# A change to a kernel

A Trainium2 kernel in raw Bass. Each change is traced through the code before it is run; then its result is given, and at the end why.

## The inputs

From the reference program:

~~~python
D_MODEL = 1024
BATCH = 1
SEQ = 256
DEPTH = 2
N_MIXERS = 2
N_CONV_LAYERS = (DEPTH + 1) // 2
N_ATTN_LAYERS = DEPTH // 2
N_HEADS = 16
HEAD_DIM = D_MODEL // N_HEADS
MOBA_BLOCK = 256
MOBA_TOP_K = 3
Q_CHUNK = 64
CONV_WIDTH = 31
D_FF = 4 * D_MODEL
N_MOD = 6
EPS = 1e-6
GRID_W = 64
CTX_LEN = 256
CHUNK = 128
A_WIDTH = 2 * D_MODEL
A_GROUPS = 8
A_GW = A_WIDTH // A_GROUPS
HEAD_DIM_2 = 64
N_HEADS_2 = D_MODEL // HEAD_DIM_2
N_KV_HEADS = N_HEADS_2 // 4
GQA_GROUP = N_HEADS_2 // N_KV_HEADS
B_WIDTH = N_HEADS_2 * HEAD_DIM_2
KV_WIDTH = N_KV_HEADS * HEAD_DIM_2
WINDOW = 128
ATT_BLOCK = 128
BAND = ATT_BLOCK + 2 * WINDOW
ROPE_AXIS_DIM = HEAD_DIM_2 // 2
ROPE_BASE = 10000.0
LN_EPS = 1e-5
NEG_INF = -1e30
_drawn_inputs = setup_inputs
def setup_inputs(seed=0):
    out = dict(first_inputs(seed))
    for name, value in second_inputs(seed + 1).items():
        if name != "x":
            out[name + "_2"] = value
    return out
def setup_inputs(seed=0):
    import zlib
    import numpy as np
    out = dict(_drawn_inputs(seed))
    spreads = {}
    factors = {'conv_b_in': 8.0,
     'conv_dw_b': 7.645,
     'conv_ln_b': 8.0,
     'conv_b_out': 8.0,
     'attn_q_norm_g': 8.0,
     'attn_k_norm_g': 6.382,
     'ctx_2': 8.0,
     'c_ctx_2': 4.108,
     'ada_b_2': 8.0,
     'ln_b_2': 4.027,
     'a_ln_g_2': 8.0,
     'a_ln_b_2': 8.0,
     'a_b_s_2': 8.0,
     'b_w_in_2': 2.703,
     'b_sink_2': 64.0,
     'b_w_out_2': 2.768}
    for name, (base, spread) in spreads.items():
        noise = np.random.default_rng([zlib.crc32(name.encode()), seed]).standard_normal(out[name].shape)
        drawn = base * np.exp(spread * noise) if base else spread * noise
        out[name] = __import__('jax').numpy.asarray(drawn.astype(out[name].dtype))
    for name, factor in factors.items():
        out[name] = (out[name] * factor).astype(out[name].dtype)
    return out
~~~

## The kernel

This version passes the check below. Parts that the changes do not touch are left out, as marked.

~~~python
import math
from contextlib import ExitStack
import numpy as np
import concourse.bass as bass
from concourse import mybir
P = 128
D = 1024
KT = D // P
T = 256
UC = 256
UNIT = KT * UC
RING = 4
SPLITS = 2
PAIRS = 3
HEADS = 16
# ... lines 16 to 18 left out
SHIFTS = 4
STEPS = 8
# ... lines 21 to 23 left out
ALPHA = math.sqrt(2.0)
EPS = 1e-6
# ... lines 26 to 36 left out
UNITS = []
for j in range(4):
    UNITS += [("conv_a", j), ("conv_g", j)]
CONV_OUT = len(UNITS)
UNITS += [("conv_out", j) for j in range(4)]
MLP0 = len(UNITS)
UNITS += mlp_units(0)
QKV = len(UNITS)
# ... lines 45 to 47 left out
MLP1 = len(UNITS)
# ... lines 49 to 57 left out
MIX_B = len(UNITS)
# ... lines 59 to 62 left out
NW = len(UNITS)
VECTORS = [(block, layer, part) for block, parts in ((1, 6), (2, 3)) for layer in range(2)
           for part in range(parts)]
VEC = {v: i for i, v in enumerate(VECTORS)}
# ... lines 67 to 73 stand in the diff
    37, 39, 41, 42,
    46, 47, 48, 49, 50, 51, 52, 53,
    55, 56, 62, 64,
# ... lines 77 to 84 left out
STREAM = []
WHERE = []
# ... lines 87 to 92 stand in the diff
        _done += 1
    two_rows = [c for c in chunks if VECTORS[c[1]][0] == 2]
    STREAM += [c for c in chunks if VECTORS[c[1]][0] == 1]
    WHERE.append(len(STREAM))
    STREAM.append(("w", s))
# ... lines 98 to 101 left out
NS = len(STREAM)
LAST_CHUNK = {c[1]: n for n, c in enumerate(STREAM) if c[0] == "mod"}
SHIFT_AT = [WHERE[s] + RING for s in (2, 4, 6, 8)]
BLOCK_2 = VEC[2, 0, 0]
COND_2_AT = STREAM.index(("mod", BLOCK_2, 0))
# ... lines 107 to 112 stand in the diff
MOD_DONE = [sum(mod_ops(i) for i in range(vi + 1)) for vi in range(len(VECTORS))]
BY_ACT = {"w1", "q", "k", "v", "a_u", "b_k", "b_v", "b_q"}
WITH_NEXT = {"conv_a"}
UPDATES = {"conv_out": 2, "w2": 2, "wo": 2, "a_out": 4, "b_out": 2}
JOINED = list(range(MLP0, MLP0 + 28)) + [QKV, QKV + 1, QKV + 2, QKV + 4, QKV + 5, QKV + 6] + list(range(MLP1, MLP1 + 6))
# ... lines 118 to 137 left out
XU_B = XU_A + 32
SET = [KT * i for i in range(12)]
# ... lines 140 to 147 stand in the diff
        LAST_UPDATE[_first + j] = (_norm, j)
LN_INDEX = {1: 0, 5: 1, 6: 2, 7: 3}
MEAN_DONE = {1: 2, 5: 7, 6: 8, 7: 11}
STAT_DONE = [1, 3, 4, 5, 6, 9, 10, 12]
LAST_XU = {2: XU_CONV, 3: XU_MLP0 + 24, 4: XU_WO}
COLS = {}
# ... lines 154 to 162 stand in the diff
NCOL = _c
CONST = {}
_c = 0
for _name, _k in (("ident", P), ("ones", P), ("head_ones", P), ("perm", P), ("slopes", 1), ("block", CHANS),
                  ("alibi", 3 * P), ("by_head", KT * HEADS), ("spread", KT * P),
                  ("window", 4 * T), ("cos", T), ("sin", T)):
    CONST[_name] = _c
    _c += _k
NCONST = _c
RESIDENT = CONST["alibi"]
# ... lines 173 to 176 left out
def build(nc, stream, cols_in, cond_in, const_in, x_in, ctx_in, ws_in, bs_in, out):
    with ExitStack() as ctx:
        def sb(name, shape, dt=F32):
            return ctx.enter_context(nc.sbuf_tensor(name, shape, dt))
        def sem(name):
            return ctx.enter_context(nc.semaphore(name))
        raw = sb("raw", [P, RING, UNIT])
        w_hi = sb("w_hi", [P, SPLITS, KT, UC], F32R)
        w_lo = sb("w_lo", [P, SPLITS, KT, UC], F32R)
        X = sb("X", [P, KT, T])
# ... lines 187 to 190 left out
        HT = sb("HT", [P, KT * T])
        cond = sb("cond", [P, 2, D])
        dot = sb("dot", [P, 2, 2, KT])
# ... lines 194 to 198 left out
        col = sb("col", [P, NCOL])
        con = sb("con", [P, RESIDENT])
# ... lines 201 to 206 left out
        mod1 = sb("mod1", [P, 12, KT])
        mod2 = sb("mod2", [P, 6, 2, KT])
        gate_b = sb("gate_b", [P, KT])
        rows = sb("rows", [P, 3, T])
        bst = sb("bst", [P, 4, 4, 6])
# ... lines 212 to 217 stand in the diff
        XH, XL = X_both[:, 0], X_both[:, 1]
        FH, FL = F_both[:, 0], F_both[:, 1]
# ... lines 220 to 225 left out
        head_ones = con[:, CONST["head_ones"]:CONST["head_ones"] + P]
# ... lines 227 to 237 left out
        def cl(name, i=0, n=1):
            return col[:, COLS[name] + i:COLS[name] + i + n]
# ... lines 240 to 257 left out
        H = HT[:, :].rearrange("p (k t) -> p k t", k=KT)
# ... lines 259 to 271 left out
        U4 = [m[:, 0:2 * SHIFTS * REACH].bitcast(F32).rearrange("p (i g x) -> p i g x", i=2, g=SHIFTS)
              for m in (FH, FL)]
        S1 = [m[:, 0:3 * 384].rearrange("p (b n) -> p b n", b=3) for m in (flat, HT)]
        PT1 = [m[:, 1152:1152 + 2 * 384].rearrange("p (b n) -> p b n", b=2) for m in (flat, HT)]
        S2 = [flat[:, 0:3 * 513].rearrange("p (b n) -> p b n", b=3),
# ... lines 277 to 283 stand in the diff
        out_stored = sem("out_stored")
        unit_consumed = sem("unit_consumed")
# ... lines 286 to 295 left out
        mod_step = sem("mod_step")
# ... lines 297 to 302 left out
        rstd_spread = sem("rstd_spread")
# ... lines 304 to 387 left out
        def value_bank(c, t):
            if c % 2:
                return prod[:, 1, 512 * t:512 * (t + 1)] if t < 2 else misc[:, t - 2, :]
            return prod[:, 2 if t < 2 else 0, 512 * (t % 2):512 * (t % 2 + 1)]
        def score_pair(p):
            return prod[:, 0 if p % 2 else 2, :]
        def tiles(w, n):
            return pair(w).rearrange("p (i t) -> p i t", i=2)[:, :, 0:n]
        A_OUT_2 = UNITS.index(("a_out", 1, 0))
# ... lines 397 to 404 stand in the diff
                sp.dma_start(raw[:, n % RING, :], stream[n]).then_inc(slot_loaded[n % RING], 16)
                if n in SHIFT_AT:
                    j = SHIFT_AT.index(n)
                    sp.wait_ge(drained["dve"], DRAINED[2 * j + 1][1])
                    if j >= 2:
                        sp.wait_ge(conv_summed, j - 1)
                    for a in (0, 1):
                        for g in range(SHIFTS):
# ... lines 413 to 420 stand in the diff
                if n == WHERE[MLP1 + RING]:
                    sp.wait_ge(acts_lo, SET[5])
                    sp.dma_start(C[:, :, :], ctx_in).then_inc(ctx_loaded, 16)
                if n == WHERE[MLP0 + 4]:
                    sp.dma_start(WS[:, :, :], ws_in).then_inc(params_loaded, 16)
                if n == WHERE[MLP0 + 8]:
                    sp.dma_start(BS[:, :, :], bs_in).then_inc(params_loaded, 16)
                if n == WHERE[MLP0 + 12]:
                    for dst, name in ((alibi, "alibi"), (by_head, "by_head"), (spread, "spread")):
                        rows_, width = dst.shape
                        sp.dma_start(dst, const_in[0:rows_, CONST[name]:CONST[name] + width])\
                            .then_inc(params_loaded, 16)
                if n == WHERE[MIX_B + 4]:
                    sp.wait_ge(g_lo, 8)
                    sp.dma_start(SM[:, :, :].rearrange("p a b -> p (a b)"),
                                 const_in[:, CONST["window"]:CONST["cos"]]).then_inc(tables_loaded, 16)
                    sp.dma_start(WS[:, 0:4, :].rearrange("p a b -> p (a b)"),
                                 const_in[:, CONST["cos"]:NCONST]).then_inc(tables_loaded, 16)
            for k in range(0, KT, 2):
                sp.wait_ge(h_final, k + 2)
                sp.dma_start(out[:, k:k + 2, :], H[:, k:k + 2, :]).then_inc(out_stored, 16)
            sp.wait_ge(out_stored, 16 * (KT // 2))
        @block.scalar
        def _(act):
            A = nc.scalar.activation
            def split_hi(w):
                n = WHERE[w]
                act.wait_ge(slot_loaded[n % RING], 16 * (n // RING + 1))
                if w >= SPLITS:
                    act.wait_ge(unit_done, w - 4 if w in AHEAD else w - SPLITS + 1)
                A(halves(w)[0].rearrange("p k c -> p (k c)"), raw[:, n % RING, :],
                  ACT.Copy).then_inc(weight_hi, 1)
# ... lines 453 to 464 left out
            def biased_hi(n, s, bias, src=H, c=0, first=None, which=range(KT)):
                first = 8 * n if first is None else first
                for k in which:
                    act.wait_ge(h_scaled, first + k + 1)
                    A(XH[:, k, c:c + T], src[:, k, :], ACT.Identity, bias=bias(k))\
                        .then_inc(acts_hi, 1)
            def modulated_hi(m, src, c, which):
                for k in which:
                    A(XH[:, k, c:c + T], src[:, k, :], ACT.Identity, bias=mod2[:, 0, m, k:k + 1],
                      scale=mod2[:, 1, m, k:k + 1]).then_inc(acts_hi, 1)
# ... lines 475 to 483 left out
            def conv_copy(j):
                act.wait_ge(conv_summed, j + 1)
                for i in range(2):
                    A(CV[:, 2 * j + i, :], conv_bank(j)[:, i, :], ACT.Identity,
                      bias=cl("conv_dw_b", 2 * j + i)).then_inc(conv_copied, 1)
# ... lines 489 to 510 left out
            def drain(w):
# ... lines 512 to 598 left out
                elif kind == "b_z":
                    j = u[1]
                    if j >= 2:
                        act.wait_ge(drained["dve"], DRAINED[UNITS.index(("b_z", j - 2))][1])
# ... lines 603 to 607 left out
                if n in (2, 3, 4):
                    squares(n, X, H, lambda k: act.wait_ge(x_updated, LAST_XU[n] + k + 1),
# ... lines 610 to 645 left out
            def attention_2(a, b):
                for p in range(a, b):
                    if p == 2:
                        roped_tiles_hi(4, 5)
                    if p < HEADS:
                        b = p % 3
                        for off in range(2):
                            act.wait_ge(pair_max, 2 * p + off + 1)
                            act.wait_ge(sink_set, 2 * p + off + 1)
                            A(S2[off][:, b, :], S2[off][:, b, :], ACT.Exp, bias=sm[:, b, off:off + 1],
                              scale=-1.0, accum_out=sm[:, b, 2 + off:3 + off]).then_inc(pair_exp, 1)
# ... lines 657 to 662 left out
                    if p >= 6 and p % 2 == 0:
                        k = (p - 6) // 2
                        act.wait_ge(o_gated, k + 1)
                        A(XH[:, k, 0:T], H[:, k, :], ACT.Copy).then_inc(acts_hi, 1)
            def boundary(n):
                if n in (MLP0, QKV, MLP1):
                    i, s, shift = {MLP0: (2, 2, 3), QKV: (3, 3, 6), MLP1: (4, 5, 9)}[n]
# ... lines 670 to 677 stand in the diff
                    squares(1, CV, H, lambda k: act.wait_ge(centred, k + 1))
                    rstd(1)
                    for k in range(KT + 2):
                        if k < KT:
                            act.wait_ge(h_scaled, 8 + k + 1)
                            A(TS[:, k, :], H[:, k, :], ACT.Sigmoid, bias=cl("conv_ln_b", k))\
                                .then_inc(silu_sigmoid, 1)
                        if k >= 2:
                            act.wait_ge(silu_done, k - 1)
                            A(XH[:, k - 2, 0:T], TS[:, k - 2, :], ACT.Copy).then_inc(acts_hi, 1)
                elif n == WO:
                    attention_1(2, KT + 5)
                elif n == MIX_A:
                    act.wait_ge(row_sums, 1)
                    act.wait_ge(f_lo, 32)
                    A(RSB, misc[:, :, :].rearrange("p a (b c) -> p (a b) c", c=P), ACT.Copy)\
                        .then_inc(row_copied, 1)
                    act.wait_ge(acts_lo, SET[8])
                    A(X[:, :, :], X[:, :, :], ACT.Copy, scale=ALPHA).then_inc(x_scaled, 1)
                elif n == MIX_B:
                    squares(5, X, H, lambda k: act.wait_ge(centred, 8 + k + 1))
                    rstd(5)
                    biased_hi(5, 8, lambda k: shift3[:, 0, k:k + 1], H, 0, 56)
                elif n == B_OUT:
                    attention_2(2, HEADS + 5)
# ... lines 703 to 714 stand in the diff
                    gelu_values(s - 2, (0, 1, 2))
                if s == WO + 1:
# ... lines 717 to 719 left out
                if s == CONV_OUT + 1:
                    shift_copies(3)
                if s < NW and s not in AHEAD:
                    split_hi(s)
                if s + 2 in AHEAD:
# ... lines 725 to 732 stand in the diff
                    drain(s - 3)
                if s >= 2 and s - 2 not in JOINED and s - 1 != A_OUT_2 and UNITS[s - 2][0] != "conv_g":
# ... lines 735 to 739 left out
                if s == COND_2_UNIT - 3:
                    act.wait_ge(cond_loaded, 32)
                    A(cond_t, cond_2, ACT.Sigmoid).then_inc(cond_sigmoid, 1)
# ... lines 743 to 746 left out
                if s in (MIX_B + 7, MIX_B + 8):
                    for k in range(4 * (s - (MIX_B + 7)), 4 * (s - (MIX_B + 6))):
                        act.wait_ge(x_restored, k + 1)
                        A(X[:, k, :], X[:, k, :], ACT.Identity, bias=beta_x[:, k:k + 1],
                          scale=ALPHA).then_inc(x_scaled, 1)
# ... lines 752 to 754 left out
                if 0 <= s - CTX_AT < 4:
                    act.wait_ge(mod_step, MOD_DONE[VEC[2, 0, 1]])
                    act.wait_ge(ctx_loaded, 16)
                    modulated_hi(1, C, T, (2 * (s - CTX_AT), 2 * (s - CTX_AT) + 1))
                if s == CTX_AT + 4:
                    act.wait_ge(acts_lo, SET[7])
                    A(C[:, :, :], C[:, :, :], ACT.Copy, scale=ALPHA).then_inc(x_scaled, 1)
                    act.wait_ge(unit_done, UNITS.index(("w1", 1, 3, 3)) + 1)
# ... lines 763 to 768 left out
            squares(7, X, H, lambda k: act.wait_ge(centred, 24 + k + 1))
            rstd(7)
            for k in range(KT):
                act.wait_ge(h_scaled, 72 + k + 1)
                A(H[:, k, :], H[:, k, :], ACT.Identity, bias=cl("ln_b_2", 8 + k)).then_inc(h_final, 1)
        @block.gpsimd
        def _(pool):
            scale = nc.gpsimd.tensor_scalar
# ... lines 777 to 781 left out
            pool.wait_ge(params_loaded, 32)
            scale(neg_sink[:, :], cl("sink", 0, HEADS), -1.0, None, ALU.mult).then_inc(sink_negated, 1)
            for p in range(KT):
                pool.wait_ge(alibi_inverse, p + 1)
                for t, (a, c) in enumerate(((0, P), (P, 3 * P))):
                    m = S1[1][:, p % 3, a:c]
                    scale(m, m, sm[:, p % 3, 10 + t:11 + t], None, ALU.mult).then_inc(alibi_scaled_pool, 1)
            pool.wait_ge(acts_lo, SET[10])
            pool.wait_ge(mod_step, MOD_DONE[-1])
            for p in range(3):
                set_sink(p)
            for p in range(HEADS):
                pool.wait_ge(pair_inverse, p + 1)
                m = S2[1][:, p % 3, 0:512]
                scale(m, m, sm[:, p % 3, 5:6], None, ALU.mult).then_inc(scaled_pool, 1)
# ... lines 797 to 799 left out
        def _(dve):
            vec = nc.vector
            stt, ts, tt = vec.scalar_tensor_tensor, vec.tensor_scalar, vec.tensor_tensor
            count = {"x": 0, "mod": 0, "dots": 0}
            def split_lo(w):
                n = WHERE[w]
                hi, lo = halves(w)
                dve.wait_ge(weight_hi, w if w in AHEAD else w + 2 if w + 1 in AHEAD else w + 1)
                ins = tt(lo.rearrange("p k c -> p (k c)"), raw[:, n % RING, :],
                         hi.rearrange("p k c -> p (k c)").bitcast(F32), ALU.subtract)
                if w in AHEAD:
                    assert WHERE[w] == WHERE[w - 1] + 1
                    ins.then_inc(ahead_split, 1)
                    dve.wait_ge(ahead_split, sorted(AHEAD).index(w) + 1)
                else:
                    ins.then_inc(unit_consumed, 2 if w + 1 in AHEAD else 1)
            def silu_cond(part, dst, c, t):
                dve.wait_ge(cond_sigmoid, part)
                tt(dst, t, c, ALU.mult).then_inc(cond_ready, 1)
                dve.wait_ge(cond_ready, part)
            def dots(n, pieces=(0, 1)):
                _, vi, quarter = STREAM[n]
                block_no = VECTORS[vi][0]
                dve.wait_ge(slot_loaded[n % RING], 16 * (n // RING + 1))
                got = dot[:, vi % 2]
                if quarter == 0 and vi >= 2 and 0 in pieces:
                    dve.wait_ge(mod_step, MOD_DONE[vi - 2])
                for i in pieces:
                    k = 2 * quarter + i
                    w = raw[:, n % RING, i * D:(i + 1) * D]
                    if block_no == 2:
                        vec.tensor_tensor_reduce(scrap, w, cond[:, 0, :], 1.0, 0.0, ALU.mult, ALU.add,
                                                 got[:, 0, k:k + 1]).then_inc(dot_done, 1)
                        dve.wait_ge(dot_done, count_dots())
                        ins = vec.tensor_tensor_reduce(w, w, cond[:, 1, :], 1.0, 0.0, ALU.mult, ALU.add,
                                                       got[:, 1, k:k + 1])
                    else:
                        ins = vec.tensor_tensor_reduce(w, w, cond[:, 0, :], 1.0, 0.0, ALU.mult, ALU.add,
# ... lines 838 to 844 stand in the diff
                return count["dots"]
# ... lines 846 to 851 stand in the diff
                if block_no == 1:
                    got = dot[:, vi % 2, 0, :]
                    m = mod1[:, 6 * layer + part, :]
                    b = cl("ada_b", 8 * (6 * layer + part), 8)
                    if part in (1, 4):
                        step(stt(out=m, in0=got, scalar=1.0, in1=b, op0=ALU.add, op1=ALU.add))
                        dve.wait_ge(mod_step, count["mod"])
# ... lines 859 to 861 left out
                    if layer == 0 and part == 2:
                        dve.wait_ge(mod_step, count["mod"])
                        step(tt(gate_b[:, :], m, cl("conv_b_out", 0, 8), ALU.mult))
                else:
# ... lines 866 to 870 left out
                    if (layer, part) == (1, 1):
                        dve.wait_ge(mod_step, count["mod"])
# ... lines 873 to 876 left out
                        dve.wait_ge(mod_step, count["mod"])
# ... lines 878 to 880 left out
            def update_x(ins_of):
                if count["x"] >= 1:
                    dve.wait_ge(x_updated, max(1, count["x"] - 7))
                ins_of().then_inc(x_updated, 1)
                count["x"] += 1
            def centre(n, src):
# ... lines 887 to 889 left out
                ts(mu, bank[:, T:2 * T], 1.0 / D, None, ALU.mult).then_inc(mean_ready, 1)
                dve.wait_ge(mean_ready, m + 1)
                for k in range(KT):
                    tt(src[:, k, :], src[:, k, :], mu, ALU.subtract).then_inc(centred, 1)
            def variance(n, eps):
                _, var, _, bank = stat_rows(n)
                dve.wait_ge(stat_done, STAT_DONE[n])
                if n in BY_TOKEN:
                    var, bank = token_rs[:, :], misc[:, :, 0]
                else:
                    bank = bank[:, 0:T]
                ts(var, bank, 1.0 / D, eps, ALU.mult, ALU.add).then_inc(var_prep, 1)
# ... lines 902 to 907 stand in the diff
                tt(DG[j], block_mask.unsqueeze(1).broadcast_to([P, DIAGS, CHANS]),
                   taps.unsqueeze(2).broadcast_to([P, DIAGS, CHANS]), ALU.mult).then_inc(diag_ready, 1)
            def scale_tile(n, k, src, dst, gain):
                stt(out=dst[:, k, :], in0=src[:, k, :], scalar=gain(k),
                    in1=misc[:, 0, T:2 * T] if n in BY_TOKEN else stat_rows(n)[2], op0=ALU.mult, op1=ALU.mult).then_inc(h_scaled, 1)
# ... lines 913 to 919 stand in the diff
                    if k >= a + 1:
                        dve.wait_ge(acts_hi, SET[s] + k)
                        stt(out=XL[:, k - 1, c:c + T], in0=dst[:, k - 1, :], scalar=bias(k - 1),
                            in1=XH[:, k - 1, c:c + T].bitcast(F32), op0=ALU.add, op1=ALU.subtract)\
                            .then_inc(acts_lo, 1)
            def modulate_and_split(s, m, src, c, first, a):
                for k in range(a, a + 3):
                    if k < a + 2:
                        ts(H[:, k, :], src[:, k, :], mod2[:, 1, m, k:k + 1],
                           mod2[:, 0, m, k:k + 1], ALU.mult, ALU.add).then_inc(h_scaled, 1)
# ... lines 930 to 934 left out
            def join(w):
# ... lines 936 to 941 left out
                tt(dst, tiles(w, T), dst, ALU.add).then_inc(drained["sum"], 1)
            def drain(w):
# ... lines 944 to 966 left out
                elif kind == "w1":
# ... lines 968 to 971 left out
                    tt(fl, ei, fh.bitcast(F32), ALU.subtract).then_inc(f_lo, 1)
                elif kind in ("w2", "wo", "b_out"):
                    gate = {"w2": (1, u[1], 5), "wo": (1, 1, 2), "b_out": (2, 1, 2)}[kind]
                    dve.wait_ge(mod_step, MOD_DONE[VEC[gate]])
                    j = u[-1]
                    for i in range(2):
# ... lines 978 to 980 left out
                        elif w in LAST and i == 0:
                            dve.wait_ge(half_done, LAST.index(w) + 1)
# ... lines 983 to 1097 left out
            def mix_values(j):
# ... lines 1099 to 1114 left out
                tt(g, g, SM[:, :, :].rearrange("p i t -> p (i t)"), ALU.mult).then_inc(g_dve, 1)
            def mix_gates(j, w):
# ... lines 1117 to 1119 left out
                ts(TZ, TZ, 0.5, 0.5, ALU.mult, ALU.add).then_inc(g_dve, 1)
                dve.wait_ge(g_dve, n + 6)
                tt(TZ, pair(w), TZ, ALU.mult).then_inc(drained["dve"], 1)
                dve.wait_ge(drained["dve"], DRAINED[w][1])
                tt(g, g, TZ, ALU.mult).then_inc(g_dve, 1)
# ... lines 1125 to 1129 left out
            def attention_1(a, b):
                dve.wait_ge(params_loaded, 112)
# ... lines 1132 to 1158 left out
            def attention_2(a, b):
                dve.wait_ge(sink_negated, 1)
                for p in range(a, b):
# ... lines 1162 to 1181 left out
                    if p >= 5 and p % 2 == 1:
                        k = (p - 5) // 2
                        dve.wait_ge(pair_out, 2 * (k + 1))
                        tt(H[:, k, :], misc[:, k % 2, 0:T], SZ[:, k, :], ALU.mult).then_inc(o_gated, 1)
                    if p >= 6 and p % 2 == 0:
                        k = (p - 6) // 2
                        dve.wait_ge(acts_hi, SET[10] + k + 1)
# ... lines 1189 to 1199 stand in the diff
                    centre(1, CV)
                    variance(1, EPS)
                    dve.wait_ge(rstd_ready, 2)
                    for k in range(KT + 3):
                        if k < KT:
                            scale_tile(1, k, CV, H, lambda k: cl("conv_ln_g", k))
                        if 1 <= k < KT + 1:
                            i = k - 1
                            dve.wait_ge(silu_sigmoid, i + 1)
                            stt(out=TS[:, i, :], in0=H[:, i, :], scalar=cl("conv_ln_b", i),
                                in1=TS[:, i, :], op0=ALU.add, op1=ALU.mult).then_inc(silu_done, 1)
                        if k >= 3:
                            i = k - 3
                            dve.wait_ge(acts_hi, SET[1] + i + 1)
                            tt(XL[:, i, 0:T], TS[:, i, :], XH[:, i, 0:T].bitcast(F32),
                               ALU.subtract).then_inc(acts_lo, 1)
                elif n == WO:
                    attention_1(2, KT + 6)
                elif n == MIX_B:
                    centre(5, X)
                    variance(5, LN_EPS)
                    scale_and_split(5, 8, X, H, lambda k: gain3[:, 0, k:k + 1],
                                    lambda k: shift3[:, 0, k:k + 1])
                elif n == B_OUT:
                    attention_2(2, HEADS + 5)
            vec.memset(U[:, :, 0:PAD], 0.0).then_inc(padded, 1)
# ... lines 1226 to 1235 stand in the diff
                if s == WO + 1:
                    attention_1(0, 2)
                if s == B_OUT + 1:
                    attention_2(0, 2)
                if s < NW:
# ... lines 1241 to 1256 stand in the diff
                    drain(s - 3)
                if s >= 2 and not early and (s - 2 not in JOINED or UNITS[s - 2][0] != "w1"):
# ... lines 1259 to 1265 left out
                if s == COND_2_UNIT - 1:
                    dve.wait_ge(mod_step, MOD_DONE[BLOCK_2 - 1])
# ... lines 1268 to 1280 left out
                if s > 1 and s - 1 in FIRST_OF_SET:
                    dve.wait_ge(mod_step, max(1, count["mod"]))
                    dve.wait_ge(unit_done, s - 1)
                    boundary(s - 1)
                if 0 <= s - CTX_AT < 4:
                    dve.wait_ge(mod_step, MOD_DONE[VEC[2, 0, 1]])
                    dve.wait_ge(ctx_loaded, 16)
                    modulate_and_split(6, 1, C, T, 40, 2 * (s - CTX_AT))
                if 0 <= s - (CTX_AT + 4) < 4:
                    j = s - (CTX_AT + 4)
                    dve.wait_ge(x_updated, XU_A - 8 + 2 * (j + 1))
                    dve.wait_ge(unit_done, UNITS.index(("w1", 1, 3, 3)) + 1)
# ... lines 1293 to 1297 left out
                scale_tile(7, k, X, H, lambda k: cl("ln_g_2", 8 + k))
        @block.tensor
        def _(pe):
            mm = nc.tensor.matmul
# ... lines 1302 to 1308 left out
            def sum_squares(n, src, which=range(KT)):
                sum_tiles(1 if n == 6 else 0, 0, src,
                          lambda k: pe.wait_ge(sq_ready, 8 * n + k + 1), which)
            def early_sums(n, j):
                which = (2 * j, 2 * j + 1)
                if n == 5:
                    for m, src in enumerate((X, C)):
                        sum_tiles(m, T, src,
                                  lambda k: pe.wait_ge(x_updated, XU_A + 16 + 4 * (j + 1)), which)
                elif n == 7:
                    pe.wait_ge(o_gated, KT)
                    sum_tiles(0, T, X, lambda k: pe.wait_ge(x_updated, XU_B + k + 1), which)
                else:
                    for k in which:
                        pe.wait_ge(sq_ready, 8 * n + k + 1)
                        for b in range(2):
                            ins = mm(misc[:, b, 0:1], H[:, k, P * b:P * (b + 1)], ones[:, 0:1],
# ... lines 1326 to 1331 stand in the diff
            def spread_rstd(n):
                pe.wait_ge(rstd_ready, n + 1)
                for b in range(2):
                    ins = mm(misc[:, 0, T + P * b:T + P * (b + 1)], token_rs[:, b:b + 1].broadcast_to([P, P]),
                             ident, start=True, stop=True)
                ins.then_inc(rstd_spread, 1)
            def conv(j):
                pe.wait_ge(diag_ready, j + 1)
                pe.wait_ge(u_shifted[j % 2], 16 * SHIFTS * SHIFTS * (j // 2 + 1))
# ... lines 1341 to 1352 left out
            def three(out, lhs_hi, lhs_lo, rhs_hi, rhs_lo, start, stop):
                mm(out, lhs_hi, rhs_hi, start=start, stop=False)
                mm(out, lhs_hi, rhs_lo, start=False, stop=False)
                return mm(out, lhs_lo, rhs_hi, start=False, stop=stop)
            def joined(out, lhs_hi, lhs_lo, rhs, start, stop):
                mm(out.rearrange("p (h t) -> p h t", h=2), lhs_hi, rhs, start=start, stop=stop)
                return mm(out[:, 0:T], lhs_lo, rhs[:, 0, :], start=False, stop=stop, skip_group_check=True)
# ... lines 1360 to 1366 stand in the diff
                        n = 14
                    pe.wait_ge(drained[who], n)
# ... lines 1369 to 1371 left out
                    pe.wait_ge(acts_lo, SET[10])
                keep_busy(w, KEEP_BUSY.get(w, 0))
# ... lines 1374 to 1381 stand in the diff
                if kind == "a_v":
                    c, h = u[1] // 2, u[1] % 2
# ... lines 1384 to 1388 left out
                    for t, k in order:
                        if h == 0 and k == 0:
                            if c >= 2:
                                pe.wait_ge(drained["value"], 4 * (c - 2) + value_order(c - 2).index(t) + 1)
# ... lines 1393 to 1415 left out
                else:
# ... lines 1417 to 1427 left out
                    order = [(i, k) for i in range(2) for k in range(KT)]
                    if s is not None or u[-1] == 0:
# ... lines 1430 to 1435 stand in the diff
                        if w in JOINED:
                            ins = joined(tiles(w, 2 * T)[:, i, :], wh[:, k, P * i:P * (i + 1)],
                                         wl[:, k, P * i:P * (i + 1)], both[:, :, k, 0:T], k == 0, k == KT - 1)
# ... lines 1439 to 1445 left out
            def after(w):
                kind = UNITS[w][0]
                if w == QKV + 4:
                    pe.wait_ge(params_loaded, 112)
                    pe.wait_ge(drained["act"], ACT_DONE[QKV + 3])
# ... lines 1451 to 1466 left out
                if w == QKV + 8:
                    pe.wait_ge(drained["act"], ACT_DONE[QKV + 7])
# ... lines 1469 to 1495 left out
                if kind == "b_z":
                    j = UNITS[w][1]
                    if j == 0:
                        pe.wait_ge(drained["act"], ACT_DONE[MIX_B + 3])
# ... lines 1500 to 1503 left out
                    if j == 2:
                        pe.wait_ge(drained["act"], ACT_DONE[UNITS.index(("b_k", 0))])
# ... lines 1506 to 1594 left out
            def boundary(n):
                if n in (MLP0, QKV, MLP1):
                    for j in (2, 3):
                        early_sums({MLP0: 2, QKV: 3, MLP1: 4}[n], j)
                elif n == CONV_OUT:
                    conv(2)
                    conv_sums(1)
                    conv(3)
                    conv_sums(2)
                    conv_sums(3)
                    sum_squares(1, H)
                elif n == WO:
# ... lines 1607 to 1612 stand in the diff
                elif n == MIX_B:
                    for j in (2, 3):
                        early_sums(5, j)
                    sum_squares(5, H)
# ... lines 1617 to 1623 stand in the diff
                unit(w)
                if w == MIX_B + 1:
                    sum_squares(6, H2)
# ... lines 1627 to 1637 left out
def _unit(w, r0, c0):
    return w[r0:r0 + D, c0:c0 + UC].reshape(KT, P, UC).transpose(1, 0, 2).reshape(P, UNIT)
# ... lines 1640 to 1649 left out
    A = 2 * D
# ... lines 1651 to 1672 left out
def _stream(f):
    weights = list(_units(f))
    out = np.empty((NS, P, UNIT), np.float32)
    for n, s in enumerate(STREAM):
        if s[0] == "w":
            out[n] = weights[s[1]]
        else:
# ... lines 1680 to 1686 stand in the diff
def _params(f):
    parts = {
        "ada_b": f["ada_b"],
# ... lines 1690 to 1696 stand in the diff
        c = _columns(v)
        out[:, COLS[name]:COLS[name] + c.shape[1]] = c
    taps = np.zeros((STEPS * SHIFTS, D), np.float32)
    taps[1:] = f["conv_dw"][0]
# ... lines 1701 to 1742 left out
def kernel(**inputs):
# ... lines 1744 to 1758 left out
    args = [nc.dram_tensor(k, a.shape, F32, kind="ExternalInput").ap() for k, a in arrays.items()]
    args.append(nc.dram_tensor("out_features", (P, KT, T), F32, kind="ExternalOutput").ap())
# ... lines 1761 to 1764 left out
~~~

## The check

Each version is built for the chip and then run in the instruction-level simulator with its race detector on. The run must end, and the outputs must be finite and agree with the reference within bounds. A version can fail by a data race, a semaphore race, a deadlock, NaN or inf, wrong values, a read of memory that it has not written, or a refusal by the build. The simulator fills memory that was never written with NaN and refuses most reads of bytes that still belong to an earlier tile. The race detector takes semaphore waits and drains, with what follows from them, as order. Queue order serves between TensorE's matmuls and transposes, except in the row-tile case below; on another engine it does not order a compute instruction's write after an earlier compute instruction's read, whatever the distance. It also counts as data races, when nothing orders them, two engines on one PSUM bank and 32-partition quadrant, reads included; two matmuls from different row tiles of one tiling mode into one bank and quadrant; and two Pool instructions in which different Q7 cores both read or both write the same 16 partitions, the cores being counted from each operand's start partition. A wait on an engine's compute instruction covers its earlier compute instructions. Most reads of SBUF or PSUM bytes last written under another tensor's name are refused, padding included.

## Change 1, to the kernel above

~~~diff
--- before.py
+++ after.py
@@ -67,7 +67,7 @@
 MOD_BEFORE = [0] * NW
 MOD_BEFORE[0] = 8
 for s in (
-    3, 3, 5, 6, 8, 8, 9, 9,
+    2, 4, 5, 6, 8, 8, 9, 9,
     9, 9, 10, 11,
     14, 15, 17, 19,
     21, 23, 25, 27, 29, 31, 33, 35,
@@ -87,6 +87,12 @@
 BESIDE = {}
 _done = 0
 for s in range(NW):
+    if s == 0:
+        STREAM += [("mod", 1, 0), ("mod", 0, 0), ("w", 0)]
+        WHERE.append(2)
+        STREAM += [("mod", part, q) for q in (1, 2, 3) for part in (1, 0)]
+        _done = 8
+        continue
     chunks = []
     for _ in range(MOD_BEFORE[s]):
         chunks.append(("mod", _done // 4, _done % 4))
@@ -107,6 +113,8 @@
 COND_2_UNIT = STREAM[COND_2_AT - 1][1]
 def mod_ops(vi):
     block, layer, part = VECTORS[vi]
+    if vi < 2:
+        return 4 * (vi + 1)
     if block == 2:
         return 8 if (layer, part) == (1, 1) else 2
     return 2 if part in (1, 4) or (layer == 0 and part == 2) else 1
@@ -140,8 +148,8 @@
 FIRST_OF_SET = {0: 0, CONV_OUT: 1, MLP0: 2, QKV: 3, WO: 4, MLP1: 5, MIX_A: 7, MIX_B: 8, B_OUT: 10}
 AHEAD = {MLP0 + 1: 1, QKV + 1: 0, MLP1 + 1: 1}
 LAST = [MLP0 - 1, QKV - 1, MLP1 - 1]
-KEEP_BUSY = {0: 6, CONV_OUT: 16, MLP0: 2, QKV: 2, MLP1: 2, MIX_B: 8}
-BY_TOKEN = (2, 3, 4)
+KEEP_BUSY = {CONV_OUT: 16, MLP0: 2, QKV: 2, MLP1: 2, MIX_B: 8}
+BY_TOKEN = (0, 2, 3, 4)
 LAST_UPDATE = {}
 for _first, _norm in ((CONV_OUT, 2), (QKV - 4, 3), (WO, 4), (MIX_B - 4, 5), (B_OUT, 7)):
     for j in range(4):
@@ -154,9 +162,9 @@
 _c = 0
 for _name, _k in (
     ("ada_b", 96), ("ada_b_2", 48), ("mix_g", 16), ("mlp_g", 16),
-    ("conv_b_in", 16), ("conv_dw", STEPS * SHIFTS * KT), ("conv_dw_b", 8), ("conv_ln_g", 8), ("conv_ln_b", 8),
+    ("conv_b_in", 16), ("conv_dw_b", 8), ("conv_ln_g", 8), ("conv_ln_b", 8),
     ("conv_b_out", 8), ("qn_g", 1), ("kn_g", 1), ("ln_g_2", 16), ("ln_b_2", 16), ("a_ln_g", 16),
-    ("a_ln_b", 16), ("sink", HEADS),
+    ("a_ln_b", 16), ("sink", HEADS), ("c", KT), ("conv_dw", STEPS * SHIFTS * KT),
 ):
     COLS[_name] = _c
     _c += _k
@@ -212,6 +220,7 @@
         mv = sb("mv", [P, 4, 2])
         vr = sb("vr", [P, 4])
         token_rs = sb("token_rs", [P, 2])
+        c_col = sb("c_col", [P, 2, KT])
         sm = sb("sm", [P, 3, 12])
         prod = ctx.enter_context(nc.psum_tensor("prod", [P, PAIRS, 1024], F32))
         misc = ctx.enter_context(nc.psum_tensor("misc", [P, 2, 512], F32))
@@ -277,7 +286,11 @@
               cond[:, :, :].rearrange("p b n -> p (b n)")[:, 0:3 * 513].rearrange("p (b n) -> p b n", b=3)]
         PT2 = V[:, 6144:8192].rearrange("p (o b n) -> p o b n", o=2, b=2)
         params_loaded = sem("params_loaded")
+        late_loaded = sem("late_loaded")
         x_loaded = sem("x_loaded")
+        col_sigmoid = sem("col_sigmoid")
+        col_ready = sem("col_ready")
+        shift_summed = sem("shift_summed")
         ctx_loaded = sem("ctx_loaded")
         tables_loaded = sem("tables_loaded")
         slot_loaded = [sem(f"slot_loaded{r}") for r in range(RING)]
@@ -397,8 +410,9 @@
         @block.sync
         def _(sp):
             sp.dma_start(cond[:, 0, :], cond_in[:, 0, :]).then_inc(cond_loaded, 16)
-            sp.dma_start(col[:, :], cols_in).then_inc(params_loaded, 16)
-            sp.dma_start(con[:, :], const_in[:, 0:RESIDENT]).then_inc(params_loaded, 16)
+            early_cols, early_con = COLS["conv_dw"], CONST["head_ones"]
+            sp.dma_start(col[:, 0:early_cols], cols_in[:, 0:early_cols]).then_inc(params_loaded, 16)
+            sp.dma_start(con[:, 0:early_con], const_in[:, 0:early_con]).then_inc(params_loaded, 16)
             for n in range(NS):
                 if n >= RING:
                     sp.wait_ge(unit_consumed, n - RING + 1)
@@ -413,8 +427,11 @@
                             sp.dma_start(U4[j % 2][CHANS * a:CHANS * (a + 1), :, g, :],
                                          U[CHANS * g:CHANS * (g + 1), 2 * j:2 * j + 2, a:a + REACH])\
                                 .then_inc(u_shifted[j % 2], 16)
-                if n == 1:
+                if n == 0:
                     sp.dma_start(X[:, :, :], x_in).then_inc(x_loaded, 16)
+                if n == 8:
+                    sp.dma_start(col[:, early_cols:], cols_in[:, early_cols:]).then_inc(late_loaded, 16)
+                    sp.dma_start(con[:, early_con:], const_in[:, early_con:RESIDENT]).then_inc(late_loaded, 16)
                 if n == WHERE[MLP0 + 20]:
                     sp.wait_ge(acts_lo, SET[2])
                     sp.dma_start(cond_2, cond_in[:, 1:3, :]).then_inc(cond_loaded, 16)
@@ -670,8 +687,6 @@
                     rstd(i)
                     act.wait_ge(unit_done, n)
                     biased_hi(i, s, lambda k: mod1[:, shift, k:k + 1])
-                elif n == 0:
-                    biased_hi(0, 0, lambda k: mod1[:, 0, k:k + 1])
                 elif n == CONV_OUT:
                     conv_copy(2)
                     conv_copy(3)
@@ -703,12 +718,17 @@
             act.wait_ge(cond_loaded, 16)
             A(cond_t[:, 0, :], cond[:, 0, :], ACT.Sigmoid).then_inc(cond_sigmoid, 1)
             act.wait_ge(params_loaded, 32)
+            A(c_col[:, 0, :], cl("c", 0, KT), ACT.Sigmoid).then_inc(col_sigmoid, 1)
             A(beta_x[:, :], cl("ln_b_2", 0, 8), ACT.Copy, scale=ALPHA).then_inc(beta_ready, 1)
             act.wait_ge(beta_ready, 1)
             act.wait_ge(x_loaded, 16)
             squares(0, X, H, lambda k: None)
             rstd(0)
-            for s in range(NW + 2):
+            split_hi(0)
+            biased_hi(0, 0, lambda k: mod1[:, 0, k:k + 1], which=range(6))
+            split_hi(1)
+            biased_hi(0, 0, lambda k: mod1[:, 0, k:k + 1], which=range(6, KT))
+            for s in range(2, NW + 2):
                 if s - 1 == A_OUT_2 or s >= 2 and UNITS[s - 2][0] == "conv_g":
                     drain(s - 2)
                 if s >= 2 and UNITS[s - 2][0] == "a_v" and UNITS[s - 2][1] % 2:
@@ -725,8 +745,6 @@
                     split_hi(s + 2)
                 if s + 1 in AHEAD:
                     nc.scalar.preload_act_table(ACT.Sqrt)
-                if s == 0:
-                    boundary(0)
                 if s - 2 in JOINED:
                     copy_block(s - 2)
                 if s - 3 in JOINED and UNITS[s - 3][0] != "w2":
@@ -838,7 +856,7 @@
                                                        got[:, 0, k:k + 1])
                     if i == 1:
                         ins.then_inc(unit_consumed, 1)
-                if n == LAST_CHUNK[vi] and 1 in pieces:
+                if vi >= 2 and n == LAST_CHUNK[vi] and 1 in pieces:
                     finish_vector(vi)
             def count_dots():
                 count["dots"] += 1
@@ -846,6 +864,22 @@
             def step(ins):
                 ins.then_inc(mod_step, 1)
                 count["mod"] += 1
+            def finish_gain(q, n):
+                dve.wait_ge(unit_consumed, n + 1)
+                m = mod1[:, 1, 2 * q:2 * q + 2]
+                step(stt(out=m, in0=dot[:, 1, 0, 2 * q:2 * q + 2], scalar=1.0,
+                         in1=cl("ada_b", KT + 2 * q, 2), op0=ALU.add, op1=ALU.add))
+                dve.wait_ge(mod_step, count["mod"])
+                step(tt(m, m, cl("mix_g", 2 * q, 2), ALU.mult))
+            def finish_shift(q):
+                dve.wait_ge(shift_summed, q + 1)
+                for i in range(2):
+                    k = 2 * q + i
+                    ins = tt(mod1[:, 0, k:k + 1], prod[:, 2, k:k + 1], cl("ada_b", k), ALU.add)
+                    if i == 0:
+                        step(ins)
+                    else:
+                        ins.then_inc(unit_consumed, 1)
             def finish_vector(vi):
                 block_no, layer, part = VECTORS[vi]
                 dve.wait_ge(unit_consumed, LAST_CHUNK[vi] + 1)
@@ -902,6 +936,8 @@
                 dve.wait_ge(var_prep, 2 * n + 1)
                 vec.reciprocal(var, var).then_inc(var_prep, 1)
             def build_blocks(j):
+                if j == 0:
+                    dve.wait_ge(late_loaded, 32)
                 if j == 3:
                     dve.wait_ge(conv_summed, 1)
                 taps = cl("conv_dw", DIAGS * j, DIAGS)
@@ -913,7 +949,7 @@
             def scale_and_split(n, s, src, dst, gain, bias, c=0, a=0, b=KT):
                 dve.wait_ge(rstd_ready, n + 1)
                 if n in BY_TOKEN:
-                    dve.wait_ge(rstd_spread, n - 1)
+                    dve.wait_ge(rstd_spread, n if n else 1)
                 for k in range(a, b + 1):
                     if k < b:
                         scale_tile(n, k, src, dst, gain)
@@ -1189,11 +1225,10 @@
                         tt(XL[:, k, 0:T], H[:, k, :], XH[:, k, 0:T].bitcast(F32), ALU.subtract)\
                             .then_inc(acts_lo, 1)
             def boundary(n):
-                if n in (0, MLP0, QKV, MLP1):
-                    i, s, scale, shift = {0: (0, 0, 1, 0), MLP0: (2, 2, 4, 3), QKV: (3, 3, 7, 6),
+                if n in (MLP0, QKV, MLP1):
+                    i, s, scale, shift = {MLP0: (2, 2, 4, 3), QKV: (3, 3, 7, 6),
                                           MLP1: (4, 5, 10, 9)}[n]
-                    if n:
-                        variance(i, EPS)
+                    variance(i, EPS)
                     scale_and_split(i, s, X, H, lambda k: mod1[:, scale, k:k + 1],
                                     lambda k: mod1[:, shift, k:k + 1])
                 elif n == CONV_OUT:
@@ -1226,10 +1261,25 @@
             dve.wait_ge(padded, 1)
             silu_cond(1, cond[:, 0, :], cond[:, 0, :], cond_t[:, 0, :])
             dve.wait_ge(params_loaded, 32)
+            dve.wait_ge(col_sigmoid, 1)
+            tt(c_col[:, 1, :], c_col[:, 0, :], cl("c", 0, KT), ALU.mult).then_inc(col_ready, 1)
             tt(gqk[:, :], cl("qn_g"), cl("kn_g"), ALU.mult).then_inc(gqk_ready, 1)
             dve.wait_ge(gqk_ready, 1)
-            at = 0
-            for s in range(NW + 2):
+            for q in range(4):
+                gain_at, shift_at = STREAM.index(("mod", 1, q)), STREAM.index(("mod", 0, q))
+                dots(gain_at)
+                finish_gain(q, gain_at)
+                if q == 0:
+                    variance(0, EPS)
+                finish_shift(q)
+                if q == 0:
+                    split_lo(0)
+                dve.wait_ge(mod_step, count["mod"])
+                dve.wait_ge(unit_consumed, shift_at + 1)
+                scale_and_split(0, 0, X, H, lambda k: mod1[:, 1, k:k + 1],
+                                lambda k: mod1[:, 0, k:k + 1], a=2 * q, b=2 * q + 2)
+            at = shift_at + 1
+            for s in range(1, NW + 2):
                 early = s - 1 == A_OUT_2 or s > 1 and (s - 1 in FIRST_OF_SET or UNITS[s - 2][0] == "conv_g")
                 if early:
                     drain(s - 2)
@@ -1241,16 +1291,11 @@
                     while at < WHERE[s]:
                         dots(at)
                         at += 1
-                        if at == 5:
-                            variance(0, EPS)
                     if s in BESIDE:
                         dots(BESIDE[s], (0,))
                     if s not in AHEAD:
                         split_lo(s)
                     at += 2 if s in BESIDE else 1
-                if s == 0:
-                    dve.wait_ge(mod_step, count["mod"])
-                    boundary(0)
                 if s - 2 in JOINED:
                     join(s - 2)
                 if s - 3 in JOINED and UNITS[s - 3][0] == "w1":
@@ -1326,6 +1371,16 @@
                                      start=(k == 0), stop=(k == KT - 1), skip_group_check=True)
                     if k == KT - 1:
                         ins.then_inc(stat_done, 1)
+            def shift_chunk(q):
+                n = STREAM.index(("mod", 0, q))
+                pe.wait_ge(col_ready, 1)
+                pe.wait_ge(slot_loaded[n % RING], 16 * (n // RING + 1))
+                for i in range(2):
+                    for k in range(KT):
+                        c = UC * k + P * i
+                        ins = mm(prod[:, 2, 2 * q + i:2 * q + i + 1], raw[:, n % RING, c:c + P],
+                                 c_col[:, 1, k:k + 1], start=(k == 0), stop=(k == KT - 1))
+                ins.then_inc(shift_summed, 1)
             def keep_busy(w, count):
                 for _ in range(count):
                     mm(tiles(w, T)[:, 0, :], ones, con[:, 0:T], start=True, stop=True)
@@ -1360,7 +1415,7 @@
             def unit(w):
                 u = UNITS[w]
                 kind = u[0]
-                pe.wait_ge(unit_consumed, WHERE[w] + 1 if w else WHERE[w] - 1)
+                pe.wait_ge(unit_consumed, WHERE[w] + 1)
                 if w >= PAIRS and kind != "a_v":
                     who, n = DRAINED[w - PAIRS]
                     if UNITS[w - PAIRS] == ("a_v", 5):
@@ -1374,8 +1429,6 @@
                 if w in (MLP0, QKV, MLP1):
                     spread_rstd({MLP0: 2, QKV: 3, MLP1: 4}[w])
                     keep_busy(w, 3)
-                if w == 0:
-                    pe.wait_ge(unit_consumed, WHERE[0] + 1)
                 def ready(k):
                     if s is not None:
                         pe.wait_ge(acts_lo, SET[s] + k + 1)
@@ -1430,6 +1483,8 @@
                         order = [(i, k) for k in range(KT) for i in range(2)]
                     for i, k in order:
                         if i == 0:
+                            if w == 0 and k in (2, 4):
+                                shift_chunk(k // 2 + 1)
                             ready(k)
                         if kind == "a_out" and u[2] == 0 and (i, k) == (0, 6):
                             pe.wait_ge(g_lo, 4 * (u[1] + 1))
@@ -1607,6 +1662,7 @@
                     attention_1(2, KT + 4)
                 elif n == MIX_A:
                     pe.wait_ge(params_loaded, 112)
+                    pe.wait_ge(late_loaded, 32)
                     for g in range(2):
                         ins = mm(misc[:, g, :], ones, WS[:, 4 * g:4 * (g + 1), :], start=True, stop=True)
                     ins.then_inc(row_sums, 1)
@@ -1617,7 +1673,11 @@
                 elif n == B_OUT:
                     attention_2(2, HEADS + 3)
             pe.wait_ge(params_loaded, 32)
-            sum_squares(0, H)
+            for j in range(4):
+                early_sums(0, j)
+            spread_rstd(0)
+            shift_chunk(0)
+            shift_chunk(1)
             for w in range(NW):
                 if w in FIRST_OF_SET:
                     boundary(w)
@@ -1680,7 +1740,7 @@
             block, layer, part = VECTORS[s[1]]
             w = f["ada_w" if block == 1 else "ada_w_2"][layer]
             c0 = D * part + 2 * P * s[2]
-            out[n] = w[:, c0:c0 + 2 * P].T.reshape(2, P, D).transpose(1, 0, 2).reshape(P, UNIT)
+            out[n] = _unit(w, 0, c0) if s[1] == 0 else w[:, c0:c0 + 2 * P].T.reshape(2, P, D).transpose(1, 0, 2).reshape(P, UNIT)
     return out
 def _columns(v):
     return v.reshape(-1, P).T
@@ -1690,7 +1750,7 @@
         "ada_b_2": f["ada_b_2"], "mix_g": f["mix_norm_g"], "mlp_g": f["mlp_norm_g"],
         "conv_b_in": f["conv_b_in"], "conv_dw_b": f["conv_dw_b"],
         "conv_ln_g": f["conv_ln_g"], "conv_ln_b": f["conv_ln_b"], "conv_b_out": f["conv_b_out"],
-        "ln_g_2": f["ln_g_2"], "ln_b_2": f["ln_b_2"], "a_ln_g": f["a_ln_g_2"], "a_ln_b": f["a_ln_b_2"],
+        "c": f["c"][0], "ln_g_2": f["ln_g_2"], "ln_b_2": f["ln_b_2"], "a_ln_g": f["a_ln_g_2"], "a_ln_b": f["a_ln_b_2"],
     }
     out = np.empty((P, NCOL), np.float32)
     for name, v in parts.items():
~~~

### Trace

1. Diff, in order:
 - `MOD_BEFORE` list: `3, 3` becomes `2, 4`.
 - `STREAM` prologue written by hand for s == 0, with gain (vi 1) and shift (vi 0) chunks interleaved.
 - `mod_ops` gives 4 and 8 for vi 0 and 1.
 - `KEEP_BUSY` loses 0, `BY_TOKEN` gains 0.
 - `COLS` gains `c`, and `conv_dw` moves last.
 - New buffer `c_col`; new semaphores `late_loaded`, `col_sigmoid`, `col_ready`, `shift_summed`.
 - SP splits the `col`/`con` loads and moves the `x_in` load to n == 0.
 - ACT: `boundary(0)` removed, the opening unrolled.
 - DVE: `finish_gain`, `finish_shift`, a four-trip opening, `build_blocks` wait, `rstd_spread` threshold.
 - PE: `shift_chunk` into `prod[:, 2, 0:8]`, its calls, and the `unit` wait on `unit_consumed`.
 - Host: vi 0 chunks laid out by `_unit`; `c` added to the columns.

2. Stream positions. n=0 gain q0, n=1 shift q0, n=2 weight 0, n=3/4 gain/shift q1, n=5/6 q2, n=7/8 q3, n=9 weight 1. `WHERE[0]` is 2, and MOD_BEFORE[1] is 0, so `WHERE[1]` is 9. DVE leaves its opening with `at = shift_at + 1` = 9 and starts at s=1, which agrees.

3. `unit_consumed`. Gain q0 raises it to 1, shift q0 to 2, `split_lo(0)` to 3. The next trips give 4/5, 6/7, 8/9. Each value n+1 is reached by the release of chunk n, all on DVE. `finish_gain` waits n+1 (1, 4, 6, 8), `shift_at + 1` is 2, 5, 7, 9, and PE waits 3 for unit 0. The SP wait n-3 frees slot n%4 only after its reader: for a shift chunk the PE read is covered because DVE waited on `shift_summed`. No slot is overwritten early.

4. `mod_step`. Each trip makes two gain steps and one shift step, 3 × 4 = 12. `mod_ops` totals 4 + 8 = 12, and `MOD_DONE[1]` is 12. `finish_vector` is skipped for vi < 2. The second column of a shift increments `unit_consumed` instead, and DVE waits that before `scale_and_split`; ACT's bias reads follow through `h_scaled`. The parameters agree.

5. Could the opening deadlock? ACT does `split_hi(0)` (n=2), six bias copies, then `split_hi(1)`, which needs n=9 in slot 1, hence `unit_consumed` >= 6, reached by gain q2. The copies for k=4,5 need trip q2, which needs shift n=6, loaded after `unit_consumed` >= 3. PE calls `shift_chunk(2)` before `ready(2)` and `shift_chunk(3)` before `ready(4)`; n=8 needs 5, available after trip q1. Trip q3 needs ACT past `split_hi(1)`, already possible. No cycle.

6. Norm 0. `early_sums(0, j)` takes the token branch: `sq_ready` 1..8 and one `stat_done` at k=7, matching `STAT_DONE[0]` = 1. `spread_rstd(0)` waits `rstd_ready` 1 and raises `rstd_spread` to 1; norms 2, 3, 4 then give 2, 3, 4, matching `n if n else 1`. PE's reads of H precede that increment, so DVE's overwrite of H by `scale_tile` is ordered.

7. Parameters. The early parts cover `ident` and `ones`, 256 columns of `con`. `params_loaded` still totals 2+2+3 DMAs = 112. `conv_dw` and the mask are read behind `late_loaded` 32, and PE's conv follows through `diag_ready`. `c_col` is written by ACT (index 0), read by DVE after `col_sigmoid`, written (index 1) by DVE, and read by PE after `col_ready`. Bytes are all written before being read.

8. Values of `shift_chunk`. The `_unit` layout places row-tile k, columns c, at `UC*k + c`; `raw[:, slot, UC*k + P*i : +P]` as lhsT against a `[P,1]` column gives the shift for feature tile 2q+i, in column 2q+i. `finish_shift` reads column k = 2q+i with `cl("ada_b", k)`. Groups run one after another, k=0 with start, so clearing bits of the bank does not change finished data. Values are right if no access collides.

9. The PSUM bank. `prod` is `[P, 3, 1024]` fp32, so pair 2 is two 2 KiB banks and columns 0..7 all lie in its first bank. Every `shift_chunk(q)` writes there over all four quadrants, and `finish_shift(q)` reads there with `tt(mod1[:, 0, k:k + 1], prod[:, 2, k:k + 1], ...)` on DVE. What orders the write of `shift_chunk(1)` after the read of `finish_shift(0)`?
 - PE's opening issues `shift_chunk(0)` and `shift_chunk(1)` back to back. The second waits only `col_ready` >= 1 and `slot_loaded[0]` >= 32, which is chunk n=4.
 - SP issues n=4 after `unit_consumed` >= 1. That value comes from the dots of gain q0, issued on DVE before `finish_shift(0)`.
 - The read in `finish_shift(0)` is published first by `mod_step` 3 and `unit_consumed` 2. Neither is in the chain to `slot_loaded[0]` = 32.
 So the second chunk's matmuls may run while DVE reads columns 0 and 1. Different columns do not help: the Trainium skill's PSUM page says engines must be kept apart by bank and quadrant, that a different address still collides, and that nothing arbitrates.

10. The middle trip has the same shape. `shift_chunk(2)` sits before `ready(2)`, after `ready(1)`, so `acts_lo` >= 2 orders only trip q0. Its chunk n=6 was loaded after `unit_consumed` >= 3, from `split_lo(0)`. DVE's `finish_shift(1)` read publishes 5. So that pair is open as well. For `shift_chunk(3)`, `ready(3)` gives `acts_lo` >= 4 (trip q1), and n=8 gives 5; the read of `finish_shift(2)` publishes 7, again open.

11. Other users of the bank: unit 0 writes pair 0. Unit 2, if in pair 2, comes after unit 0's `ready(7)`, which follows `finish_shift(3)`; that use is ordered.

12. Weighing: counters, layout, ring and progress agree. The unordered PE write against the DVE read in the first bank of `prod` pair 2 occurs on three of the four trips, and no semaphore chain covers it, so an order-based detector should report it early. The forecast is a data race as a PSUM bank conflict, first between `shift_chunk(1)` and `finish_shift(0)`.

Verdict before the run: it fails with a data race (chance of passing: 7 in 100).

### Result

The version failed with a data race.

~~~text
PsumBankConflict: PSUM bank conflict (core 0): DVE READ(prod) and the earlier PE WRITE(prod) both use PSUM bank 4, partitions 0-31, and nothing orders them: the earlier instruction is PE instruction #43 and engine DVE is only synchronized with PE instructions through #34.
Prior Instruction I-4565 :  PE Matmult out=[dt.float32@prod_set+2051:[[3072, 128], [1, 1]]] in=[dt.float32@c_col_set+8:[[16, 128], [1, 1]], dt.float32@raw_set+128:[[8192, 128], [1, 128]]] start_tensor_calc=True stop_tensor_calc=False tile_size=(128, 128) tile_position=(0, 0) 
Current Instruction I-2323 : DVE TensorTensor wait:S[shift_summed]>=1 out=[dt.float32@mod1_set:[[96, 128], [1, 1]]] in=[dt.float32@prod_set+2048:[[3072, 128], [1, 1]], dt.float32@col_set:[[570, 128], [1, 1]]] op=AluOpType.add  update:S[mod_step]++1
~~~

## Trying a fix

Step 9 found it: column 3 (prod_set+2051, slot 0 of raw) is the write of shift_chunk(1), PE #43; column 0 (prod_set+2048) is the read of finish_shift(0), ordered through #34. Step 10 names the other pairs. Each later shift_chunk must wait for the preceding finish_shift.

~~~diff
--- before.py
+++ after.py
@@ -1373,4 +1373,6 @@
                         ins.then_inc(stat_done, 1)
             def shift_chunk(q):
+                if q:
+                    pe.wait_ge(unit_consumed, STREAM.index(("mod", 0, q - 1)) + 1)
                 n = STREAM.index(("mod", 0, q))
                 pe.wait_ge(col_ready, 1)
~~~

The waits are for 2, 5 and 7, each raised by the second read of finish_shift for the preceding trip, so bank 4 alternates in order. DVE makes all these increments in order. Each awaited trip needs only shift chunks that PE has already issued and tiles that ACT can supply, so no cycle appears. No count or space changes. The remaining risk is a second fault in left-out lines, such as rstd(0) in its token form, or parameters now loaded late. Chance of passing: 85 in 100.

The patched version passed the check.

The run confirms that waits for `unit_consumed` at 2, 5 and 7 clear the conflict under the check and that the opening still ends; the patched version was not run on a chip. The patch cures the fault: PE writes the bank again only after DVE's preceding reads. It gives up the overlap of `shift_chunk(q)` with the work before `finish_shift(q - 1)` ends, and keeps the rest of the change.

## Why change 1 failed

The deciding rule is in the checker text and the Trainium skill's page on PSUM: two engines must not use one bank and quadrant unordered, even at different columns.

Before the change these lines had no such pair. The shift was summed by DVE's dot products into `dot` in SBUF, so PE wrote no partial result there for DVE to collect.

A chip would be harmed too when the accesses coincide: the skill page reports `PSUM_COLLISION` with status 1004 and wrong data for the reader, disjoint columns included (not run here).

The trace in hindsight. Step 9 decided it. The recounts hold: 12 `mod_step` increments, `params_loaded` 112, `slot_loaded[0]` 32, and `unit_consumed` 3 and 5 before chunks 6 and 8. Step 10's two further pairs follow from the code but were not reported, since the run stopped at the first; the repair's wait covers them as well. The patched version, which keeps the opening's stream order, settles the doubts of steps 5 to 8 about progress, norm 0, loads and values under the check. Step 11 rested on the left-out mapping of units to pairs, with its "if in pair 2".

To carry over. When small PE results are packed into columns of one PSUM bank and another engine reads each as it completes, check that every matmul into that bank, on a quadrant that is read, is ordered before or after each read; otherwise the results need separate banks or separate quadrants.
